# A change to a kernel

A Trainium2 kernel in raw Bass. Each change is traced through the code before it is run; then its result is given, and at the end why.

## The inputs

From the reference program:

~~~python
D_MODEL = 1024
BATCH = 1
SEQ = 256
DEPTH = 1
DEC_BATCH = 8
DEC_SEQ = 4
PAST_LEN = 256
PAGE_SIZE = 128
HEAD_DIM = 64
H_A = 8
HKV_A = 1
G_A = H_A // HKV_A
H_IDX = 8
D_IDX = 64
TOPK_A_MAX = 256
H_B = 8
HKV_B = 2
G_B = H_B // HKV_B
MOBA_BLOCK = 256
TOPK_B = 3
D_FF = 2752
ROPE_THETA = 10000.0
EPS = 1e-6
Q_BLOCK = 128
W_QA = H_A * HEAD_DIM
W_KA = HKV_A * HEAD_DIM
W_VA = HKV_A * HEAD_DIM
W_QI = H_IDX * D_IDX
W_KI = D_IDX
W_WI = H_IDX
W_QB = H_B * HEAD_DIM
W_KB = HKV_B * HEAD_DIM
W_VB = HKV_B * HEAD_DIM
N_IN = W_QA + W_KA + W_VA + W_QI + W_KI + W_WI + W_QB + W_KB + W_VB + 2 * D_MODEL
kernel_name = "hybrid_dsa_moba_macaron_step"
_drawn_inputs = setup_inputs
def setup_inputs(seed: int = 0) -> dict:
    key = jax.random.key(seed)
    ks = jax.random.split(key, 32)
    n_pages = PAST_LEN // PAGE_SIZE
    n_used = DEC_BATCH * n_pages
    n_pool = n_used + n_used // 4
    def nrm(k, shape, scale=1.0):
        return jax.random.normal(k, shape, jnp.float32) * scale
    def gain(k, shape):
        return 1.0 + 0.01 * jax.random.normal(k, shape, jnp.float32)
    page_table = jax.random.permutation(ks[7], n_pool)[:n_used].reshape(DEC_BATCH, n_pages).astype(jnp.int32)
    return {
        "x_prompt": nrm(ks[0], (BATCH, SEQ, D_MODEL)),
        "x_sample": nrm(ks[1], (DEC_BATCH, DEC_SEQ, D_MODEL)),
        "cache_k_a": nrm(ks[2], (DEPTH, n_pool, PAGE_SIZE, HKV_A, HEAD_DIM)),
        "cache_v_a": nrm(ks[3], (DEPTH, n_pool, PAGE_SIZE, HKV_A, HEAD_DIM)),
        "cache_kidx_a": nrm(ks[4], (DEPTH, n_pool, PAGE_SIZE, D_IDX)),
        "cache_k_b": nrm(ks[5], (DEPTH, n_pool, PAGE_SIZE, HKV_B, HEAD_DIM)),
        "cache_v_b": nrm(ks[6], (DEPTH, n_pool, PAGE_SIZE, HKV_B, HEAD_DIM)),
        "page_table": page_table,
        "ffn1_norm": gain(ks[8], (DEPTH, D_MODEL)),
        "ffn1_w_in": nrm(ks[9], (DEPTH, D_MODEL, 2 * D_FF), D_MODEL ** -0.5),
        "ffn1_w_out": nrm(ks[10], (DEPTH, D_FF, D_MODEL), D_FF ** -0.5),
        "mix_norm": gain(ks[11], (DEPTH, D_MODEL)),
        "w_in": nrm(ks[12], (DEPTH, D_MODEL, N_IN), D_MODEL ** -0.5),
        "q_norm_a": gain(ks[13], (DEPTH, HEAD_DIM)),
        "k_norm_a": gain(ks[14], (DEPTH, HEAD_DIM)),
        "q_norm_b": gain(ks[15], (DEPTH, HEAD_DIM)),
        "k_norm_b": gain(ks[16], (DEPTH, HEAD_DIM)),
        "gate_bias": nrm(ks[17], (DEPTH, 2 * D_MODEL), 0.01),
        "w_up_a": nrm(ks[18], (DEPTH, H_A * HEAD_DIM, D_MODEL), (H_A * HEAD_DIM) ** -0.5),
        "w_up_b": nrm(ks[19], (DEPTH, H_B * HEAD_DIM, D_MODEL), (H_B * HEAD_DIM) ** -0.5),
        "w_out": nrm(ks[20], (DEPTH, D_MODEL, D_MODEL), D_MODEL ** -0.5),
        "ffn2_norm": gain(ks[21], (DEPTH, D_MODEL)),
        "ffn2_w_in": nrm(ks[22], (DEPTH, D_MODEL, 2 * D_FF), D_MODEL ** -0.5),
        "ffn2_w_out": nrm(ks[23], (DEPTH, D_FF, D_MODEL), D_FF ** -0.5),
    }
def setup_inputs(seed=0):
    import zlib
    import numpy as np
    out = dict(_drawn_inputs(seed))
    spreads = {}
    factors = {'ffn1_norm': 7.722,
     'mix_norm': 4.898,
     'q_norm_a': 52.953,
     'k_norm_a': 32.371,
     'q_norm_b': 56.998,
     'k_norm_b': 22.032,
     'gate_bias': 64.0,
     'ffn2_norm': 42.088}
    for name, (base, spread) in spreads.items():
        noise = np.random.default_rng([zlib.crc32(name.encode()), seed]).standard_normal(out[name].shape)
        drawn = base * np.exp(spread * noise) if base else spread * noise
        out[name] = __import__('jax').numpy.asarray(drawn.astype(out[name].dtype))
    for name, factor in factors.items():
        out[name] = (out[name] * factor).astype(out[name].dtype)
    return out
~~~

## The kernel

This version passes the check below. Parts that the changes do not touch are left out, as marked.

~~~python
from contextlib import ExitStack
import numpy as np
import concourse.bass as bass
from concourse import mybir
F32 = mybir.dt.float32
F32R = mybir.dt.float32r
BF16 = mybir.dt.bfloat16
I32 = mybir.dt.int32
ALU = mybir.AluOpType
ACT = mybir.ActivationFunctionType
AX = mybir.AxisListType.X
P = 128
EPS = 1e-6
ROPE_THETA = 10000.0
NEG = -float(2.0 ** 100)
TAKEN = -3.0e38
TAKEN_LIMIT = -2.0e38
NP_TOK, N_SEQ, N_NEW = 256, 8, 4
NS_TOK = N_SEQ * N_NEW
N = NP_TOK + NS_TOK
PAST = 256
PAGE = 128
NPG = PAST // PAGE
HD = 64
HEADS = 8
TOPK_PROMPT = NP_TOK // 4
TOPK_SAMPLE = (PAST + N_NEW) // 4
NK_S = PAST + NS_TOK
D = 1024
KB = D // P
DFF = 2752
FB = -(-DFF // P)
FTAIL = DFF - (FB - 1) * P
NR, NU = 6, 4
AHEAD = NU
C_ID, C_BLK, C_ONE = 0, P, 2 * P
C_COS, C_SIN = 3 * P, 3 * P + N
C_CAUSAL = C_SIN + N
C_MASKS = C_CAUSAL + 2 * P
C_EXP = C_MASKS + NK_S
C_EXPT = C_EXP + 2 * P
C_HSEL = C_EXPT + 2 * NS_TOK
C_QSEL = C_HSEL + HEADS
C_ALL = C_QSEL + 2 * 4 * HEADS
IDX, MOBA, DSA = 0, 1, 2
def head_of(kind, block, half):
    return block + 4 * half if kind == MOBA else 2 * block + half
def shape_constants():
    c = np.zeros((P, C_ALL), np.float32)
    half = HD // 2
    inv = (np.float32(ROPE_THETA) ** (-np.arange(half, dtype=np.float32) / np.float32(half))).astype(np.float32)
    pos = np.concatenate([np.arange(NP_TOK), np.tile(PAST + np.arange(N_NEW), N_SEQ)]).astype(np.float32)
    ang = (pos[None, :] * inv[:, None]).astype(np.float32)
    c[:, C_COS:C_COS + N] = np.tile(np.cos(ang), (4, 1))
    c[:, C_SIN:C_SIN + N] = np.tile(np.concatenate([-np.sin(ang), np.sin(ang)]), (2, 1))
    p = np.arange(P)
    c[p, C_ID + p] = 1.0
    c[:, C_BLK:C_BLK + P] = (p[:, None] // HD == p[None, :] // HD) / HD
    c[:, C_ONE:C_ONE + P] = 1.0 / D
    keys = np.arange(2 * P)
    c[:, C_CAUSAL:C_CAUSAL + 2 * P] = np.where(keys[None, :] <= P + p[:, None], 0.0, NEG)
    b, t = np.arange(NS_TOK) // N_NEW, np.arange(NS_TOK) % N_NEW
    c[:NS_TOK, C_MASKS + PAST:C_MASKS + NK_S] = np.where(
        (b[:, None] == b[None, :]) & (t[None, :] <= t[:, None]), 0.0, NEG)
    rb, rh, rt = p // 32, p % 32 // N_NEW, p % N_NEW
    for g in range(2):
        e = (b[:, None] == 4 * g + rb[None, :]) & (t[:, None] == rt[None, :])
        c[:NS_TOK, C_EXP + g * P:C_EXP + (g + 1) * P] = e
        c[:, C_EXPT + g * NS_TOK:C_EXPT + (g + 1) * NS_TOK] = e.T
    c[:, C_HSEL:C_HSEL + HEADS] = rh[:, None] == np.arange(HEADS)[None, :]
    for kind in (MOBA, DSA):
        for m in range(4):
            for half in range(2):
                c[half * HD:(half + 1) * HD, C_QSEL + ((kind - 1) * 4 + m) * HEADS + head_of(kind, m, half)] = 1.0 / HD
    return c
def weight_plan():
# ... lines 77 to 108 left out
    def project(*cols):
        units.append((KB, sum(w for w, _ in cols), [(0, P, 0, KB, sum(w for w, _ in cols[:i]), w, "w_in", 0, at)
                                                    for i, (w, at) in enumerate(cols)]))
# ... lines 112 to 131 left out
    return units, first
def packed_weights(weights):
    units, _ = weight_plan()
    out = np.zeros((len(units), P, KB, P), np.float32)
    for v, (_, _, pieces) in enumerate(units):
        for p0, np_, k0, nk, c0, w, name, r0, s0 in pieces:
            piece = weights[name][r0:r0 + nk * np_, s0:s0 + w].reshape(nk, np_, w)
            out[v, p0:p0 + np_, k0:k0 + nk, c0:c0 + w] = piece.transpose(1, 0, 2)
    return out
U_QI, U_KAI, U_KB, U_VB, U_VW, U_QB, U_QA, U_GATE, U_END = 0, 4, 5, 6, 7, 8, 12, 16, 32
NORMED = [U_KAI, U_KB]
SCALED = NORMED + list(range(U_QB, U_QA + 4))
LAST_QUERY = {U_KB: 0, U_QB + 3: 1, U_QA + 3: 2}
ROTATED = [u for u in range(U_GATE) if u not in (U_VB, U_VW)]
GAIN_OF = {U_KAI: 41, U_KB: 43} | {u: 42 for u in range(U_QB, U_QB + 4)} | {u: 40 for u in range(U_QA, U_QA + 4)}
GAIN_ROWS = 44
T_VB, T_VA, T_WI, T_ALL = 0, 2 * HD, 3 * HD, 3 * HD + HEADS
X_PARTS = ((0, 2), (2, 4), (4, KB))
WARM = 16
Y_PARTS = ((0, 4), (4, 6), (6, 7), (7, KB))
N_STEPS = 24
STEPS_OF_SLOT = {11 + i: [2 * i, 2 * i + 1] for i in range(4)} | {16 + 2 * i: [8 + 2 * i, 9 + 2 * i] for i in range(8)}
TOK_SLOT, SCORE_SLOT = 10, 15
ROT_DELAY = 3
N_ROOTS = 2
POWER_SLOT, EXPAND_SLOT = {13: MOBA, 17: DSA}, {17: MOBA, 21: DSA}
HALF_HD = HD // 2
SEARCH_SLOT, SEARCH_STEPS = 15, 2
def step_kind(m):
    kind, a = divmod(m, 8)
    return (kind, 1, a) if a < 4 else (kind, 0, a - 4) if a < 6 else (kind, 2, a - 6)
def step_heads(form, i):
    return (i % 2, [i - i % 2, i - i % 2 + 1], 2 * P) if form == 1 else (i, [0, 1, 2, 3], P)
def out_group(m):
    kind, form, i = step_kind(m)
    g = (kind - 1) * 3 + {1: 0, 0: 1, 2: 2}[form]
    return g, i == {1: 3, 0: 1, 2: 1}[form]
def build(nc, a, o):
    units, first = weight_plan()
    ctx = ExitStack()
    with ctx:
        sems = {}
        def sem(name):
            sems[name] = ctx.enter_context(nc.semaphore(name))
            return sems[name]
        here = [-(-nc.sbuf_base // 128) * 128]
        def sb(name, shape, dt=F32, at=None):
            size = int(np.prod(shape[1:])) * (2 if dt == BF16 else 4)
            where = here[0] if at is None else at
            t = nc.alloc_sbuf_tensor_at(name, shape, dt, offset=where)
            if at is None:
                here[0] += -(-size // 32) * 32
            return t, where
        def new(name, shape, dt=F32):
            return sb(name, shape, dt)[0]
        raw = new("raw", [P, NR, KB, P])
        whi = new("whi", [P, NU, KB, P], F32R)
        wlo = new("wlo", [P, NU, KB, P], F32R)
        x = new("x", [P, KB, N])
        nhi = new("nhi", [P, KB, N], F32R)
        nlo = new("nlo", [P, KB, N], F32R)
        hhi, at_h = sb("hhi", [P, FB, N], F32R)
        hlo, at_hlo = sb("hlo", [P, FB, N], F32R)
        warm, _ = sb("warm", [P, 512], BF16, at=at_hlo)
        blk = lambda i: at_h + i * N * 4
        sq, _ = sb("sq", [P, KB, N], at=blk(0))
        qi, _ = sb("qi", [P, 4, N], at=blk(0))
        qb, _ = sb("qb", [P, 4, N], at=blk(4))
        qa, _ = sb("qa", [P, 4, N], at=blk(8))
        bhi, _ = sb("bhi", [P, 4, N], F32R, at=blk(0))
        blo, _ = sb("blo", [P, 4, N], F32R, at=blk(12))
        ahi, _ = sb("ahi", [P, 4, N], F32R, at=blk(4))
        alo, _ = sb("alo", [P, 4, N], F32R, at=blk(16))
        gates, _ = sb("gates", [P, 16, N], at=blk(20))
        kv, _ = sb("kv", [P, 5, N], at=blk(36))
        roots, _ = sb("roots", [P, N_ROOTS, N], at=blk(16))
        masksb, _ = sb("masksb", [NS_TOK, NK_S], BF16, at=blk(43))
        expb, _ = sb("expb", [NS_TOK, 2 * P], BF16, at=blk(43) + 2 * NK_S)
        kt, at_kt = sb("kt", [P, 3, N_SEQ, PAST])
        kt_pages = kt[:, :, :, :].rearrange("p c b (j k) -> p c (b j) k", k=PAGE)
        mhi, _ = sb("mhi", [P, KB, N], F32R, at=blk(36))
        mlo, _ = sb("mlo", [P, KB, N], F32R, at=at_kt)
        va_pg = new("va_pg", [P, N_SEQ * NPG, HD])
        vb_pg = new("vb_pg", [P, N_SEQ * NPG, P])
        cst = new("cst", [P, C_ALL])
        gains = new("gains", [P, GAIN_ROWS])
        ptab = new("ptab", [1, N_SEQ * NPG], I32)
        tmp = new("tmp", [P, 2, 1, N])
        act_tmp = new("act_tmp", [P, 2, 1, N])
        rms, ssq = act_tmp[:, 0, 0, :], act_tmp[:, 1, 0, :]
        rstd = new("rstd", [P, N])
        sq_block = (act_tmp[:, 0, 0, :], rstd[:, :])
# ... lines 224 to 248 left out
        ps = [ctx.enter_context(nc.psum_tensor(f"ps{i}", [P, 512], F32)) for i in range(8)]
        zloc = ([qi[:, i, :] for i in range(4)] + [kv[:, i, :] for i in (0, 2, 3, 4)]
                + [qb[:, i, :] for i in range(4)] + [qa[:, i, :] for i in range(4)])
        KT_OF = {IDX: 0, MOBA: 1, DSA: 2}
        Q_OF = {IDX: qi, MOBA: qb, DSA: qa}
        K_OF = {IDX: kv[:, 1, :], MOBA: kv[:, 2, :], DSA: kv[:, 0, :]}
        c_ = lambda at, n, rows_=P: cst[0:rows_, at:at + n]
        raw_in = [sem(f"raw_in{i}") for i in range(NR)]
        (first_in, second_in, consts_in, gains_in, ptab_in, pages_in, out_done) = [sem(s) for s in
            "first_in second_in consts_in gains_in ptab_in pages_in out_done".split()]
        x_in = [sem(f"x_in{i}") for i in range(len(X_PARTS))]
        scaled_gains, masks_ready, warm_ready = [sem(s) for s in "scaled_gains masks_ready warm_ready".split()]
        (squares_ready, ms_done, root_ready, n_hi, n_lo) = [sem(s) for s in
            "squares_ready ms_done root_ready n_hi n_lo".split()]
        w_hi, w_lo, unit_done = [sem(s) for s in "w_hi w_lo unit_done".split()]
        first_hi, first_lo, x_squared, sq_sum, sq_left = [sem(s) for s in
# ... lines 265 to 284 left out
        LOOP_UNITS, LOOP_PAIRS = 12, 6
        KEYS_AFTER = 18
        SWAP_AFTER = 11
        SWAP_INC = 16 * P // HALF_HD
        G_LOOPS = FB // 2 // 3
        G_HEAD = 2
        D_LOOPS = D // P // 4
        FIRST_HALF = KB // 2
        PAGE_DMAS = 16 * 7 * N_SEQ * NPG
        MS_AFTER = (2, 1)
        SQUARES = (1, 2, 3)
        MS_BANK = (7, 0, 7)
        BANKS_FREE = 3
        DOWN_FREE = 3
        UP_A_BANK = (0, 1, 4, 5)
        UP_B_BANK = (6, 7, 2, 3)
        def landed(v):
            return 16 * (v // NR + 1)
        LANDED_A_TURN = 16 * (LOOP_UNITS // NR)
        def x_part(k):
            return next(i for i, (a_, b_) in enumerate(X_PARTS) if a_ <= k < b_)
        def index_among(u, those):
            return those.index(u)
        def sample_columns(ap, kind, s):
            order = "p (b s m t) -> p s m b t" if kind == MOBA else "p (b m s t) -> p s m b t"
            return ap.rearrange(order, b=N_SEQ, m=4, s=2, t=N_NEW)[:, s]
        def z_bank(u):
            return (6, 7, 1, 2)[u] if u < 4 else 6 + u % 2
        def last_of_bank(u):
            return u - 2 if u >= 6 else u - 4
        Q_BANK = {MOBA: 5, DSA: 4}
        index_probs = lambda m: (probs, probsT)[m // 2 % 2][:, m % 2, :]
        def q_scales(m):
            kind, form, i = step_kind(m)
            if form == 2:
                return rcol[:, kind - 1, i:i + 1]
            half, blocks, _ = step_heads(form, i)
            c0 = form * HEADS + head_of(kind, blocks[0], half)
            step = head_of(kind, 1, 0) - head_of(kind, 0, 0)
            return rq_neg[:, kind - 1, c0:c0 + step * (len(blocks) - 1) + 1:step]
        def prompt_mask(kind, form):
            return ((c_(C_CAUSAL, 2 * P) if kind == MOBA else acc1[:]) if form == 1
                    else (c_(C_CAUSAL + P, P) if kind == MOBA else acc0[:]))
        def out_views(t, bank, kind, form):
            if form < 2:
                return [(t[:, :, form * P:(form + 1) * P], bank[:, :].rearrange("p (m q) -> p m q", m=4))]
            halves = [slice(s * HD, (s + 1) * HD) for s in range(2)]
            return [(t[h, :, NP_TOK:N].rearrange("p m (b t) -> p m b t", t=N_NEW),
                     sample_columns(bank[h, 0:2 * P], kind, s)) for s, h in enumerate(halves)]
        block = ctx.enter_context(nc.Block())
        @block.sync
        def _(sp):
            def load_x(i):
                k0, k1 = X_PARTS[i]
                sp.dma_start(x[:, k0:k1, :], a["x"][:, k0:k1, :]).then_inc(x_in[i], 16)
            def load(v, it=None):
                at = 0 if it is None else LOOP_UNITS * it
                if v >= NR:
                    sp.wait_ge(w_hi, v - NR + 1 + at)
                    sp.wait_ge(w_lo, v - NR + 1 + at)
                nk = units[v][0]
                src = a["weights"][v] if it is None else a["weights"][bass.ds(v + at, 1)].rearrange("u p k c -> (u p) k c")
                if v == 0:
                    half = slice(0, FIRST_HALF)
                    sp.dma_start(raw[:, 0, half, :], src[:, half, :]).then_inc(first_in, 16)
                    load_x(0)
                    load_x(1)
                    sp.dma_start(raw[:, 1, half, :], a["weights"][1][:, half, :]).then_inc(second_in, 16)
                    half = slice(FIRST_HALF, KB)
                    sp.dma_start(raw[:, 0, half, :], src[:, half, :]).then_inc(raw_in[0], 16)
                    load_x(2)
                elif v == 1:
                    half = slice(FIRST_HALF, KB)
                    sp.dma_start(raw[:, 1, half, :], src[:, half, :]).then_inc(raw_in[1], 16)
                else:
                    sp.dma_start(raw[:, v % NR, 0:nk, :], src[:, 0:nk, :]).then_inc(raw_in[v % NR], 16)
            def swap_halves(u):
                i = index_among(u, ROTATED)
                if u in SCALED:
                    sp.wait_ge(zg_ready, index_among(u, SCALED) + 1)
                else:
                    sp.wait_ge(z_ready, u + 1)
                if i >= 2:
                    sp.wait_ge(z_final, i - 1)
                for b in range(P // HALF_HD):
                    to = (b ^ 1) * HALF_HD
                    sp.dma_start(rot_tmp[to:to + HALF_HD, i % 2, :],
                                 zloc[u][b * HALF_HD:(b + 1) * HALF_HD]).then_inc(swapped[i % 2], 16)
            for f in (1, 2):
# ... lines 374 to 384 left out
                if f == 1:
                    for v in range(first["P"], first["G2"]):
# ... lines 387 to 389 left out
                        if v - first["P"] == KEYS_AFTER:
                            sp.wait_ge(z_final, index_among(U_KAI, ROTATED) + 1)
                            for half in range(2):
                                sp.dma_start(kv[half * HD:(half + 1) * HD, 1, :], kv[HD:P, 0, :]).then_inc(keys_apart, 16)
                        if v - first["P"] == KEYS_AFTER + 1:
                            sp.wait_ge(keys_apart, 32)
                            sp.dma_start(kv[HD:P, 0, :], kv[0:HD, 0, :]).then_inc(keys_twice, 16)
            for k0, k1 in Y_PARTS:
                sp.wait_ge(down_evac, DOWN_FREE + KB + k1)
                sp.dma_start(o["y"][:, k0:k1, :], x[:, k0:k1, :]).then_inc(out_done, 16)
            sp.wait_ge(out_done, 16 * (5 + len(Y_PARTS)))
        @block.gpsimd
        def _(pool):
            pool_ops = [0]
            def squares(r, ready, base):
                n = pool_ops[0]
                for k in range(KB + 1):
                    if k < KB:
                        pool.wait_ge(ready, base + k + 1)
                        if k >= 3:
                            pool.wait_ge(pool_chain, n + 2 * k - 2)
                        dst = sq_block[k % 2] if k else ssq
                        nc.gpsimd.tensor_tensor(dst, x[:, k, :], x[:, k, :], ALU.mult).then_inc(pool_chain, 1)
                    if k >= 2:
                        pool.wait_ge(pool_chain, n + 2 * k - 2)
                        ins = nc.gpsimd.tensor_tensor(ssq, ssq, sq_block[(k - 1) % 2], ALU.add)
                        ins.then_inc(*((pool_chain, 1) if k < KB else (squares_ready, 1)))
                pool_ops[0] += 2 * KB - 2
# ... lines 418 to 421 left out
            nc.gpsimd.tensor_tensor(sq[:, 0, :], sq[:, 0, :], sq[:, 2, :], ALU.add).then_inc(sq_left, 1)
            nc.gpsimd.dma_start(ptab[:], a["page_table"].rearrange("a b -> (a b)")[None, :]).then_inc(ptab_in, 16)
            pool.wait_ge(ptab_in, 16)
            n_pool = a["cache_v_a"].shape[0]
            with pool.Fori(0, N_SEQ * NPG) as i:
                page = pool.value_load(ptab[0:1, bass.ds(i, 1)], min_val=0, max_val=n_pool - 1)
                at = bass.ds(i, 1)
                for name, dst in (("cache_kidx_a", kt_pages[0:HD, 0, at, :]), ("cache_kidx_a", kt_pages[HD:P, 0, at, :]),
# ... lines 430 to 432 left out
                    nc.gpsimd.dma_start(dst, a[name][bass.ds(page, 1), :, :].rearrange("o p d -> p o d"))\
                        .then_inc(pages_in, 16)
            squares(1, down_evac, DOWN_FREE)
            def sample_queries(kind):
                if kind == IDX:
                    nc.gpsimd.memset(qz[:], 0.0).then_inc(qz_zero, 1)
                    pool.wait_ge(qz_zero, 1)
                for s in range(2):
                    half = slice(s * HD, (s + 1) * HD)
                    dst = sample_columns(qz[half, kind, :], kind, s)
                    src = Q_OF[kind][half, :, NP_TOK:N].rearrange("p m (b t) -> p m b t", t=N_NEW)
                    nc.gpsimd.tensor_copy(dst, src).then_inc(qz_ready, 1)
                    pool.wait_ge(qz_ready, 2 * kind + s + 1)
            for u in range(U_END):
                if u - ROT_DELAY in ROTATED:
# ... lines 448 to 450 left out
                    pool.wait_ge(swapped[i % 2], SWAP_INC * (i // 2 + 1))
                    nc.gpsimd.tensor_tensor(z, z, c_(C_COS, N), ALU.mult).then_inc(rot_cos, 1)
                    pool.wait_ge(rot_cos, i + 1)
                    pool.wait_ge(rot_ready, i + 1)
                    nc.gpsimd.tensor_tensor(z, z, rot_tmp[:, i % 2, :], ALU.add).then_inc(rot_sum if normed_u else z_final, 1)
                    if normed_u:
# ... lines 457 to 459 left out
                        r = HD if u - ROT_DELAY == U_KAI else P
                        nc.gpsimd.tensor_tensor(z[0:r], z[0:r], roots[0:r, n % N_ROOTS, :], ALU.mult).then_inc(z_final, 1)
                    if u - ROT_DELAY in LAST_QUERY:
                        pool.wait_ge(z_final, i + 1)
# ... lines 464 to 474 left out
                    for s in range(2):
                        nc.gpsimd.tensor_copy(va2[:, s * HD:(s + 1) * HD], tok[0:NS_TOK, 2, T_VA:T_WI]).then_inc(va2_ready, 1)
                        pool.wait_ge(va2_ready, s + 1)
            squares(2, o_evac, 0)
        @block.scalar
        def _(act):
            act.dma_start(gains[:], a["gain_cols"]).then_inc(gains_in, 16)
            def split_hi(v, it=0):
                nk, w, _ = units[v]
                act.wait_ge(raw_in[v % NR], landed(v) + LANDED_A_TURN * it)
                if v >= NU:
                    act.wait_ge(unit_done, v - NU + 1 + LOOP_UNITS * it)
                nc.scalar.activation(whi[:, v % NU, 0:nk, 0:w], raw[:, v % NR, 0:nk, 0:w], ACT.Copy)\
                    .then_inc(w_hi, 1)
            def first_split_hi(v, half):
                act.wait_ge(raw_in[v] if half else (first_in, second_in)[v], 16)
                ks = slice(half * FIRST_HALF, (half + 1) * FIRST_HALF)
                nc.scalar.activation(whi[:, v, ks, :], raw[:, v, ks, :], ACT.Copy).then_inc(w_hi if half else first_hi, 1)
            def square(k):
                nc.scalar.activation(sq[:, k, :], x[:, k, :], ACT.Square).then_inc(x_squared, 1)
            preloads = [0]
            act.wait_ge(masks_ready, 1)
            def preload(function):
                c = 5 + preloads[0]
                preloads[0] += 1
                nc.scalar.activation(eps_col[:, c:c + 1], eps_col[:, 0:1], function)
            def root(r):
                act.wait_ge(ms_done, r + 1)
                nc.scalar.activation(rms, ps[MS_BANK[r]][:, 0:N], ACT.Sqrt, bias=eps_col[:, 0:1]).then_inc(root_ready, 1)
            def norm_hi(r, k, it=0):
                if r == 0:
                    act.wait_ge(x_in[x_part(k)], 16)
                elif r == 1:
                    act.wait_ge(down_evac, DOWN_FREE + k + 1 + 4 * it)
                else:
                    act.wait_ge(o_evac, k + 1)
                at = slice(k, k + 1) if isinstance(it, int) else bass.ds(4 * it + k, 1)
                g = slice(KB * r + k, KB * r + k + 1) if isinstance(it, int) else bass.ds(4 * it + KB * r + k, 1)
                nc.scalar.activation(nhi[:, at, :], x[:, at, :], ACT.Copy, scale=gains[:, g]).then_inc(n_hi, 1)
            preload(ACT.Copy)
            first_split_hi(0, 0)
            act.wait_ge(gains_in, 16)
            for k in range(KB):
                norm_hi(0, k)
                if k == FIRST_HALF - 1:
                    first_split_hi(1, 0)
                    first_split_hi(0, 1)
            act.dma_start(cst[:], a["constants"]).then_inc(consts_in, 16)
            first_split_hi(1, 1)
            for v in (2, 3):
                split_hi(v)
                for k in range(4 * (v - 2), 4 * (v - 1)):
                    square(k)
# ... lines 528 to 551 left out
            def gate_up(f):
                for p in range(G_HEAD):
                    pair(f, p)
                with act.Fori(0, G_LOOPS) as it:
                    for p in range(G_HEAD, G_HEAD + LOOP_PAIRS):
                        pair(f, p, it)
                for p in range(G_HEAD + G_LOOPS * LOOP_PAIRS, FB):
                    pair(f, p)
            def down_turn(it):
                v0 = first["D1"]
                for j in range(LOOP_UNITS):
                    if j % 6 >= 4:
                        norm_hi(1, 2 * (j // 6) + j % 6 - 4, it)
                    split_hi(v0 + j + AHEAD, it)
# ... lines 566 to 601 left out
            def outputs_hi(m):
                if m >= 8 and out_group(m)[1]:
                    g = out_group(m)[0]
                    kind, form, _ = step_kind(m)
                    act.wait_ge(pv_done, m - 8 + 1)
                    dst_t = bhi if kind == MOBA else ahi
                    for dst, src in out_views(dst_t, ps[5 - g % 2], kind, form):
                        ins = nc.scalar.activation(dst, src, ACT.Copy)
                    ins.then_inc(out_hi, 1)
            for u in range(U_END):
# ... lines 612 to 616 left out
                if u == TOK_SLOT:
# ... lines 618 to 623 left out
                    for name, b, w in (("k_a", 0, HD), ("kidx", 1, HD), ("k_b", 2, P), ("v_b", 3, P), ("v_a", 4, HD)):
                        act.dma_start(o[name], kv[0:w, b, :]).then_inc(out_done, 16)
                split_hi(vp + u + AHEAD)
                for m in STEPS_OF_SLOT.get(u, []):
# ... lines 628 to 639 left out
                if u in SCALED:
# ... lines 641 to 647 left out
                    r = HD if u == U_KAI else P
                    nc.scalar.activation(z[0:r], z[0:r], ACT.Copy, scale=gains[0:r, GAIN_OF[u]:GAIN_OF[u] + 1]).then_inc(zg_ready, 1)
            evict(N_STEPS - 2)
            evict(N_STEPS - 1)
            preload(ACT.Sigmoid)
            vu = first["U"]
            def gate(j):
                for b in (j, 8 + j):
                    act.wait_ge(z_ready, U_GATE + b + 1)
                    nc.scalar.activation(gates[:, b, :], gates[:, b, :], ACT.Sigmoid,
                                         bias=gains[:, 24 + b:25 + b]).then_inc(sig_ready, 1)
            gate(0)
            outputs_hi(N_STEPS - 1)
            gate(1)
            gate(2)
            gate(3)
            act.wait_ge(out_done, 16 * 5)
            for j in range(8):
                split_hi(vu + j + AHEAD)
# ... lines 667 to 680 left out
        def _(dve):
            chained = [0]
            def link(ins):
                chained[0] += 1
                ins.then_inc(dve_chain, 1)
                dve.wait_ge(dve_chain, chained[0])
            def split_lo(v, it=0):
                nk, w, _ = units[v]
                dve.wait_ge(w_hi, v + 1 + LOOP_UNITS * it)
                nc.vector.tensor_tensor(wlo[:, v % NU, 0:nk, 0:w], raw[:, v % NR, 0:nk, 0:w],
                                        whi[:, v % NU, 0:nk, 0:w].bitcast(F32), ALU.subtract).then_inc(w_lo, 1)
            def first_split_lo(v, half):
                if half:
                    dve.wait_ge(w_hi, v + 1)
                else:
                    dve.wait_ge(first_hi, v + 1)
                ks = slice(half * FIRST_HALF, (half + 1) * FIRST_HALF)
                nc.vector.tensor_tensor(wlo[:, v, ks, :], raw[:, v, ks, :], whi[:, v, ks, :].bitcast(F32),
                                        ALU.subtract).then_inc(w_lo if half else first_lo, 1)
            nc.vector.memset(warm[:], 1.0).then_inc(warm_ready, 1)
            nc.vector.memset(eps_col[:, 0:1], EPS).then_inc(masks_ready, 1)
            nc.vector.memset(eps_col[:, 3:4], -0.5).then_inc(minus_half, 1)
            nc.vector.memset(eps_col[:, 1:2], 0.0).then_inc(pair_free, BANKS_FREE)
            nc.vector.memset(eps_col[:, 2:3], 0.0).then_inc(down_evac, DOWN_FREE)
            dve.wait_ge(gains_in, 16)
            for c in (40, 42):
                nc.vector.tensor_scalar(gains[:, c:c + 1], gains[:, c:c + 1], HD ** -0.5, None, ALU.mult).then_inc(scaled_gains, 1)
            def norm_lo(r, k, it=0):
                dve.wait_ge(n_hi, KB * r + k + 1 + 4 * it)
                at = slice(k, k + 1) if isinstance(it, int) else bass.ds(4 * it + k, 1)
                g = slice(KB * r + k, KB * r + k + 1) if isinstance(it, int) else bass.ds(4 * it + KB * r + k, 1)
                nc.vector.scalar_tensor_tensor(nlo[:, at, :], x[:, at, :], gains[:, g], nhi[:, at, :].bitcast(F32),
                                               ALU.mult, ALU.subtract).then_inc(n_lo, 1)
            def inverse_rms(r):
                dve.wait_ge(root_ready, r + 1)
                link(nc.vector.reciprocal(rstd[:], rms))
            first_split_lo(0, 0)
            for k in range(KB):
                norm_lo(0, k)
                if k == FIRST_HALF - 1:
                    first_split_lo(1, 0)
                    first_split_lo(0, 1)
            first_split_lo(1, 1)
            for v in (2, 3):
                split_lo(v)
            for k in (4, 6):
                dve.wait_ge(x_squared, k + 2)
                link(nc.vector.tensor_tensor(sq[:, k, :], sq[:, k, :], sq[:, k + 1, :], ALU.add))
            link(nc.vector.tensor_tensor(sq[:, 4, :], sq[:, 4, :], sq[:, 6, :], ALU.add))
            dve.wait_ge(sq_left, 1)
            nc.vector.tensor_tensor(sq[:, 0, :], sq[:, 0, :], sq[:, 4, :], ALU.add).then_inc(squares_ready, 1)
            dve.wait_ge(consts_in, 16)
            def pair(f, p, it=0):
                v = first[f"G{f}"] + 2 * p + 1
# ... lines 735 to 747 left out
                nc.vector.tensor_tensor(act_tmp[0:w, p % 2, 0, :], bank[0:w, 0:N], rstd[0:w, :],
                                        ALU.mult).then_inc(gate_scaled, 1)
                if gp >= 2:
                    dve.wait_ge(h_lo, gp - 1 + LOOP_PAIRS * it)
                nc.vector.tensor_tensor(tmp[0:w, p % 2, 0, :], up_bank[up, 0:N], rstd[up, :],
                                        ALU.mult).then_inc(pair_free, 1)
                if p not in (0, 1, FB - 2):
                    split_lo(v - 1 + AHEAD, it)
                dve.wait_ge(silu_done, gp + 1 + LOOP_PAIRS * it)
                dve.wait_ge(pair_free, gp + 1 + BANKS_FREE + LOOP_PAIRS * it)
                nc.vector.tensor_tensor(tmp[0:w, p % 2, 0, :], act_tmp[0:w, p % 2, 0, :], tmp[0:w, p % 2, 0, :],
                                        ALU.mult).then_inc(prod_ready, 1)
                if p not in (0, FB - 2, FB - 1):
                    split_lo(v + AHEAD, it)
# ... lines 762 to 766 left out
            def gate_up(f):
                for p in range(G_HEAD):
                    pair(f, p)
                with dve.Fori(0, G_LOOPS) as it:
                    for p in range(G_HEAD, G_HEAD + LOOP_PAIRS):
                        pair(f, p, it)
                for p in range(G_HEAD + G_LOOPS * LOOP_PAIRS, FB):
                    pair(f, p)
# ... lines 775 to 800 left out
            def search_step(c):
                for work, rounds, final, mask, last_count in searches:
                    r = work.shape[0]
                    if 0 <= c < rounds:
                        link(nc.vector.max(best[0:r, :], work[:]))
                        if c == rounds - 1 and last_count:
                            link(nc.vector.memset(best[0:r, last_count:8], TAKEN))
                        link(nc.vector.match_replace(work[:], best[0:r, :], work[:], TAKEN))
                    if c == rounds:
                        link(nc.vector.tensor_scalar(work[:], work[:], TAKEN_LIMIT, NEG, ALU.is_gt, ALU.mult))
                        nc.vector.tensor_tensor(final[:], work[:], mask, ALU.add).then_inc(sel_ready, 1)
                    c -= rounds + 1
# ... lines 813 to 865 left out
            def outputs_lo(m):
                if m >= 8 and out_group(m)[1]:
                    g = out_group(m)[0]
                    kind, form, _ = step_kind(m)
                    dve.wait_ge(out_hi, g + 1)
                    if g == 3:
                        dve.wait_ge(z_final, len(ROTATED))
                    lo_t, hi_t = (blo, bhi) if kind == MOBA else (alo, ahi)
                    for (dst, src), (hi, _) in zip(out_views(lo_t, ps[5 - g % 2], kind, form),
                                                   out_views(hi_t, ps[5 - g % 2], kind, form)):
                        ins = nc.vector.tensor_tensor(dst, src, hi.bitcast(F32), ALU.subtract)
                    ins.then_inc(out_lo, 1)
            def key_inverse_rms(u):
                i = index_among(u, NORMED)
                dve.wait_ge(zroot_ready, i + 1)
                nc.vector.reciprocal(roots[:, i % N_ROOTS, :], roots[:, i % N_ROOTS, :]).then_inc(zrstd_ready, 1)
            for u in range(U_END):
# ... lines 883 to 920 left out
                if u - ROT_DELAY in ROTATED:
                    i = index_among(u - ROT_DELAY, ROTATED)
                    dve.wait_ge(swapped[i % 2], SWAP_INC * (i // 2 + 1))
                    nc.vector.tensor_tensor(rot_tmp[:, i % 2, :], rot_tmp[:, i % 2, :], c_(C_SIN, N), ALU.mult).then_inc(rot_ready, 1)
                for m in late:
                    attend_late(m)
                if u - 1 == U_KAI:
                    key_inverse_rms(U_KAI)
                if u == TOK_SLOT:
                    dve.wait_ge(tok_ready, 3)
                    nc.vector.tensor_scalar(wi_p[:], tok[:, 0:2, T_WI:T_ALL], HEADS ** -0.5, HD ** -0.5,
                                            ALU.mult, ALU.mult).then_inc(wi_ready, 1)
                    dve.wait_ge(wi_ready, 1)
                    dve.wait_ge(wexp_ps, 1)
# ... lines 935 to 938 left out
                    for g in range(2):
                        nc.vector.tensor_scalar(wexp[:, g, :], c_(C_EXPT + g * NS_TOK, NS_TOK), wcol[:, g:g + 1], None,
                                                ALU.mult).then_inc(wexp_ready, 1)
            vu = first["U"]
            def merged_lo(j):
                dve.wait_ge(m_hi, j + 1)
                nc.vector.tensor_tensor(mlo[:, j, :], tmp[:, j % 2, 0, :], mhi[:, j, :].bitcast(F32), ALU.subtract).then_inc(m_lo, 1)
            def gate_b(j):
                dve.wait_ge(sig_ready, 2 * j + 2)
                dve.wait_ge(up_b_done, j + 1)
                nc.vector.tensor_tensor(gates[:, 8 + j, :], gates[:, 8 + j, :], ps[UP_B_BANK[j % 4]][:, 0:N],
                                        ALU.mult).then_inc(b_gated, 1)
            gate_b(0)
            outputs_lo(N_STEPS - 1)
# ... lines 953 to 955 left out
            for j in range(8):
                dve.wait_ge(unit_done, vu + j + 1)
                nc.vector.tensor_tensor(gates[:, j, :], gates[:, j, :], ps[UP_A_BANK[j % 4]][:, 0:N],
                                        ALU.mult).then_inc(a_gated, 1)
                dve.wait_ge(a_gated, j + 1)
                dve.wait_ge(b_gated, j + 1)
# ... lines 962 to 982 left out
        def _(pe):
            def unit(v, out, xs, it=0, kl=None, start=True, stop=True, x_sem=None, x_base=0, done=None):
                nk, w, _ = units[v]
                if v < 2:
# ... lines 987 to 1000 left out
                if done is not False:
                    ins.then_inc(unit_done if done is None else done, 1)
            def tail_block(v, out):
                last = units[v][0] - 1
                nc.tensor.matmul(out[:, 0:N], whi[:, v % NU, last, :], hhi[:, FB - 1, :], start=False, stop=False)
                nc.tensor.matmul(out[:, 0:N], wlo[:, v % NU, last, :], hhi[:, FB - 1, :],
                                 start=False, stop=True).then_inc(unit_done, 1)
            ident = c_(C_ID, P)
            pe.wait_ge(warm_ready, 1)
            for _ in range(WARM):
                nc.tensor.matmul(ps[MS_BANK[0]][:, :], warm[:, 0:P], warm[:], start=True, stop=True)
            def mean_square(r):
                if r == 0:
                    pe.wait_ge(consts_in, 16)
                pe.wait_ge(squares_ready, SQUARES[r])
                nc.tensor.matmul(ps[MS_BANK[r]][:, 0:N], c_(C_ONE, P), sq[:, 0, :] if r == 0 else ssq,
                                 start=True, stop=True).then_inc(ms_done, 1)
            normed = lambda k: (nhi[:, k, :], nlo[:, k, :], P)
            def two_units(v, outs, cut, x_base, between=None):
                for g in range(2):
                    unit(v + g, outs[g], normed, kl=range(cut), done=False, x_sem=n_lo, x_base=x_base)
                if between is not None:
                    mean_square(between)
                for g in range(2):
                    unit(v + g, outs[g], normed, kl=range(cut, KB), start=False, x_sem=n_lo, x_base=x_base)
            def pair(f, p, it=0, r=None):
                v = first[f"G{f}"] + 2 * p
                pe.wait_ge(pair_free, (f - 1) * FB + p + 1 + LOOP_PAIRS * it)
# ... lines 1029 to 1038 left out
            def gate_up(f, r):
                for p in range(G_HEAD):
                    pair(f, p, r=r if p == 0 else None)
                with pe.Fori(0, G_LOOPS) as it:
                    for p in range(G_HEAD, G_HEAD + LOOP_PAIRS):
                        pair(f, p, it)
                v = first[f"G{f}"] + 2 * (FB - 2)
                for i, (p, g) in enumerate(((FB - 2, 0), (FB - 1, 0), (FB - 2, 1))):
                    if g == 0:
                        pe.wait_ge(pair_free, (f - 1) * FB + p + 1)
                    unit(v + i, ps[2 * (p % 3) + g], normed)
            def down_turn(f, it, q0=0):
                v = first[f"D{f}"] + 6 * q0
                for q in range(2):
                    pe.wait_ge(down_evac, KB * (f - 1) + 2 * (q0 + q) + DOWN_FREE - 2 + 4 * it)
                    for t in range(3):
                        pe.wait_ge(h_lo, (f - 1) * FB + min(FB, KB * (t + 1)))
                        for m in range(2):
                            hidden = lambda k, t=t: (hhi[:, KB * t + k, :], hlo[:, KB * t + k, :], P)
                            unit(v + 6 * q + 2 * t + m, ps[(6, 4)[q] + m], hidden, it, start=t == 0, stop=t == 2,
                                 kl=range(KB if t < 2 else FB - 1 - 2 * KB), done=None if t < 2 else False)
                            if t == 2:
                                tail_block(v + 6 * q + 2 * t + m, ps[(6, 4)[q] + m])
# ... lines 1062 to 1064 left out
            def logits(m):
# ... lines 1066 to 1075 left out
                if form == 2:
                    pe.wait_ge(qz_ready, 2 * (kind + 1))
                    pe.wait_ge(pages_in, PAGE_DMAS)
                if m == 8:
                    pe.wait_ge(masks_ready, 3)
# ... lines 1081 to 1110 left out
            def sample_scores():
                pe.wait_ge(wexp_ready, 2)
                for g in range(2):
                    pe.wait_ge(soft_done, 6 + g + 1)
                    nc.tensor.matmul(ps[3][0:NS_TOK, 0:NK_S], wexp[:, g, :], index_probs(6 + g)[:, 0:NK_S],
                                     start=g == 0, stop=g == 1).then_inc(score_ps, 1)
# ... lines 1117 to 1177 left out
            for u in range(U_END):
# ... lines 1179 to 1215 left out
                if u - 1 in NORMED:
                    i = index_among(u - 1, NORMED)
                    pe.wait_ge(zsq_ready, i + 1)
                    if i:
                        pe.wait_ge(zroot_ready, i)
                    nc.tensor.matmul(ps[5][:, 0:N], c_(C_BLK, P), act_tmp[:, i % 2, 0, :], start=True, stop=True).then_inc(zms_done, 1)
                if u == TOK_SLOT:
                    pe.wait_ge(tok_ready, 3)
# ... lines 1224 to 1263 left out
WIDE_GAINS = "ffn1_norm mix_norm ffn2_norm gate_bias".split()
HEAD_GAINS = "q_norm_a k_norm_a q_norm_b k_norm_b".split()
LAYER_WEIGHTS = "ffn1_w_in ffn1_w_out w_in w_up_a w_up_b w_out ffn2_w_in ffn2_w_out".split()
def kernel(**inputs):
    import concourse.bacc as bacc
    from concourse.bass_utils import run_bass_kernel_spmd
    nc = bacc.Bacc("TRN2", target_bir_lowering=False, num_devices=1)
    get = lambda name: np.asarray(inputs[name])
    laid = {"weights": packed_weights({n: get(n)[0] for n in LAYER_WEIGHTS})}
    tokens = np.concatenate([get("x_prompt").reshape(NP_TOK, D), get("x_sample").reshape(NS_TOK, D)])
    laid["x"] = tokens.reshape(N, KB, P).transpose(2, 1, 0)
    rows = [get(n).reshape(-1, P) for n in WIDE_GAINS] + [np.tile(get(n).reshape(1, HD), (1, 2)) for n in HEAD_GAINS]
    laid["gain_cols"] = np.concatenate(rows).T
    laid["constants"] = shape_constants()
    laid["page_table"] = get("page_table")
    pool = get("cache_k_a").shape[1]
    laid["cache_k_a"] = get("cache_k_a").reshape(pool, PAGE, HD).transpose(0, 2, 1)
    laid["cache_kidx_a"] = get("cache_kidx_a").reshape(pool, PAGE, HD).transpose(0, 2, 1)
    laid["cache_k_b"] = get("cache_k_b").reshape(pool, PAGE, 2 * HD).transpose(0, 2, 1)
# ... lines 1283 to 1285 left out
    a = {n: nc.dram_tensor(f"in_{n}", v.shape, mybir.dt.from_np(v.dtype), kind="ExternalInput").ap()
         for n, v in laid.items()}
    o = {"y": nc.dram_tensor("out_y", (P, KB, N), F32, kind="ExternalOutput").ap()}
    for name, w in (("k_a", HD), ("v_a", HD), ("kidx", HD), ("k_b", P), ("v_b", P)):
        o[name] = nc.dram_tensor(f"out_{name}", (w, N), F32, kind="ExternalOutput").ap()
# ... lines 1291 to 1293 left out
    new = {n: r[f"out_{n}"].T for n in ("k_a", "v_a", "kidx", "k_b", "v_b")}
# ... lines 1295 to 1299 left out
~~~

## The check

Each version is built for the chip and then run in the instruction-level simulator with its race detector on. The run must end, and the outputs must be finite and agree with the reference within bounds. A version can fail by a data race, a semaphore race, a deadlock, NaN or inf, wrong values, a read of memory that it has not written, or a refusal by the build. The simulator fills memory that was never written with NaN and refuses most reads of bytes that still belong to an earlier tile.

## Change 1, to the kernel above

~~~diff
--- before.py
+++ after.py
@@ -146,8 +146,9 @@
 GAIN_OF = {U_KAI: 41, U_KB: 43} | {u: 42 for u in range(U_QB, U_QB + 4)} | {u: 40 for u in range(U_QA, U_QA + 4)}
 GAIN_ROWS = 44
 T_VB, T_VA, T_WI, T_ALL = 0, 2 * HD, 3 * HD, 3 * HD + HEADS
-X_PARTS = ((0, 2), (2, 4), (4, KB))
-WARM = 16
+X_PARTS = ((0, 4), (4, KB))
+GAIN_PAD = 128
+WARM = 20
 Y_PARTS = ((0, 4), (4, 6), (6, 7), (7, KB))
 N_STEPS = 24
 STEPS_OF_SLOT = {11 + i: [2 * i, 2 * i + 1] for i in range(4)} | {16 + 2 * i: [8 + 2 * i, 9 + 2 * i] for i in range(8)}
@@ -187,12 +188,14 @@
         raw = new("raw", [P, NR, KB, P])
         whi = new("whi", [P, NU, KB, P], F32R)
         wlo = new("wlo", [P, NU, KB, P], F32R)
-        x = new("x", [P, KB, N])
+        xg, at_x = sb("xg", [P, GAIN_PAD + KB * N])
+        gains, _ = sb("gains", [P, GAIN_PAD], at=at_x)
+        x, _ = sb("x", [P, KB, N], at=at_x + 4 * GAIN_PAD)
         nhi = new("nhi", [P, KB, N], F32R)
         nlo = new("nlo", [P, KB, N], F32R)
         hhi, at_h = sb("hhi", [P, FB, N], F32R)
         hlo, at_hlo = sb("hlo", [P, FB, N], F32R)
-        warm, _ = sb("warm", [P, 512], BF16, at=at_hlo)
+        warm, _ = sb("warm", [P, 256], BF16, at=at_hlo)
         blk = lambda i: at_h + i * N * 4
         sq, _ = sb("sq", [P, KB, N], at=blk(0))
         qi, _ = sb("qi", [P, 4, N], at=blk(0))
@@ -214,7 +217,6 @@
         va_pg = new("va_pg", [P, N_SEQ * NPG, HD])
         vb_pg = new("vb_pg", [P, N_SEQ * NPG, P])
         cst = new("cst", [P, C_ALL])
-        gains = new("gains", [P, GAIN_ROWS])
         ptab = new("ptab", [1, N_SEQ * NPG], I32)
         tmp = new("tmp", [P, 2, 1, N])
         act_tmp = new("act_tmp", [P, 2, 1, N])
@@ -254,8 +256,8 @@
         K_OF = {IDX: kv[:, 1, :], MOBA: kv[:, 2, :], DSA: kv[:, 0, :]}
         c_ = lambda at, n, rows_=P: cst[0:rows_, at:at + n]
         raw_in = [sem(f"raw_in{i}") for i in range(NR)]
-        (first_in, second_in, consts_in, gains_in, ptab_in, pages_in, out_done) = [sem(s) for s in
-            "first_in second_in consts_in gains_in ptab_in pages_in out_done".split()]
+        (first_in, second_in, consts_in, ptab_in, pages_in, out_done) = [sem(s) for s in
+            "first_in second_in consts_in ptab_in pages_in out_done".split()]
         x_in = [sem(f"x_in{i}") for i in range(len(X_PARTS))]
         scaled_gains, masks_ready, warm_ready = [sem(s) for s in "scaled_gains masks_ready warm_ready".split()]
         (squares_ready, ms_done, root_ready, n_hi, n_lo) = [sem(s) for s in
@@ -291,7 +293,7 @@
         D_LOOPS = D // P // 4
         FIRST_HALF = KB // 2
         PAGE_DMAS = 16 * 7 * N_SEQ * NPG
-        MS_AFTER = (2, 1)
+        MS_AFTER = (3, 1)
         SQUARES = (1, 2, 3)
         MS_BANK = (7, 0, 7)
         BANKS_FREE = 3
@@ -335,8 +337,8 @@
         @block.sync
         def _(sp):
             def load_x(i):
-                k0, k1 = X_PARTS[i]
-                sp.dma_start(x[:, k0:k1, :], a["x"][:, k0:k1, :]).then_inc(x_in[i], 16)
+                k0, k1 = (0 if k == 0 else GAIN_PAD + k * N for k in X_PARTS[i])
+                sp.dma_start(xg[:, k0:k1], a["gains_x"][:, k0:k1]).then_inc(x_in[i], 16)
             def load(v, it=None):
                 at = 0 if it is None else LOOP_UNITS * it
                 if v >= NR:
@@ -348,11 +350,10 @@
                     half = slice(0, FIRST_HALF)
                     sp.dma_start(raw[:, 0, half, :], src[:, half, :]).then_inc(first_in, 16)
                     load_x(0)
+                    sp.dma_start(raw[:, 1, half, :], a["weights"][1][:, half, :]).then_inc(second_in, 16)
                     load_x(1)
-                    sp.dma_start(raw[:, 1, half, :], a["weights"][1][:, half, :]).then_inc(second_in, 16)
                     half = slice(FIRST_HALF, KB)
                     sp.dma_start(raw[:, 0, half, :], src[:, half, :]).then_inc(raw_in[0], 16)
-                    load_x(2)
                 elif v == 1:
                     half = slice(FIRST_HALF, KB)
                     sp.dma_start(raw[:, 1, half, :], src[:, half, :]).then_inc(raw_in[1], 16)
@@ -478,7 +479,6 @@
             squares(2, o_evac, 0)
         @block.scalar
         def _(act):
-            act.dma_start(gains[:], a["gain_cols"]).then_inc(gains_in, 16)
             def split_hi(v, it=0):
                 nk, w, _ = units[v]
                 act.wait_ge(raw_in[v % NR], landed(v) + LANDED_A_TURN * it)
@@ -513,11 +513,11 @@
                 nc.scalar.activation(nhi[:, at, :], x[:, at, :], ACT.Copy, scale=gains[:, g]).then_inc(n_hi, 1)
             preload(ACT.Copy)
             first_split_hi(0, 0)
-            act.wait_ge(gains_in, 16)
             for k in range(KB):
                 norm_hi(0, k)
                 if k == FIRST_HALF - 1:
                     first_split_hi(1, 0)
+                if k == FIRST_HALF + 1:
                     first_split_hi(0, 1)
             act.dma_start(cst[:], a["constants"]).then_inc(consts_in, 16)
             first_split_hi(1, 1)
@@ -702,9 +702,6 @@
             nc.vector.memset(eps_col[:, 3:4], -0.5).then_inc(minus_half, 1)
             nc.vector.memset(eps_col[:, 1:2], 0.0).then_inc(pair_free, BANKS_FREE)
             nc.vector.memset(eps_col[:, 2:3], 0.0).then_inc(down_evac, DOWN_FREE)
-            dve.wait_ge(gains_in, 16)
-            for c in (40, 42):
-                nc.vector.tensor_scalar(gains[:, c:c + 1], gains[:, c:c + 1], HD ** -0.5, None, ALU.mult).then_inc(scaled_gains, 1)
             def norm_lo(r, k, it=0):
                 dve.wait_ge(n_hi, KB * r + k + 1 + 4 * it)
                 at = slice(k, k + 1) if isinstance(it, int) else bass.ds(4 * it + k, 1)
@@ -719,8 +716,11 @@
                 norm_lo(0, k)
                 if k == FIRST_HALF - 1:
                     first_split_lo(1, 0)
+                if k == FIRST_HALF + 1:
                     first_split_lo(0, 1)
             first_split_lo(1, 1)
+            for c in (40, 42):
+                nc.vector.tensor_scalar(gains[:, c:c + 1], gains[:, c:c + 1], HD ** -0.5, None, ALU.mult).then_inc(scaled_gains, 1)
             for v in (2, 3):
                 split_lo(v)
             for k in (4, 6):
@@ -1008,7 +1008,7 @@
             ident = c_(C_ID, P)
             pe.wait_ge(warm_ready, 1)
             for _ in range(WARM):
-                nc.tensor.matmul(ps[MS_BANK[0]][:, :], warm[:, 0:P], warm[:], start=True, stop=True)
+                nc.tensor.matmul(ps[MS_BANK[0]][:, 0:256], warm[:, 0:P], warm[:], start=True, stop=True)
             def mean_square(r):
                 if r == 0:
                     pe.wait_ge(consts_in, 16)
@@ -1271,9 +1271,10 @@
     get = lambda name: np.asarray(inputs[name])
     laid = {"weights": packed_weights({n: get(n)[0] for n in LAYER_WEIGHTS})}
     tokens = np.concatenate([get("x_prompt").reshape(NP_TOK, D), get("x_sample").reshape(NS_TOK, D)])
-    laid["x"] = tokens.reshape(N, KB, P).transpose(2, 1, 0)
     rows = [get(n).reshape(-1, P) for n in WIDE_GAINS] + [np.tile(get(n).reshape(1, HD), (1, 2)) for n in HEAD_GAINS]
-    laid["gain_cols"] = np.concatenate(rows).T
+    laid["gains_x"] = np.zeros((P, GAIN_PAD + KB * N), np.float32)
+    laid["gains_x"][:, 0:GAIN_ROWS] = np.concatenate(rows).T
+    laid["gains_x"][:, GAIN_PAD:] = tokens.reshape(N, KB, P).transpose(2, 1, 0).reshape(P, KB * N)
     laid["constants"] = shape_constants()
     laid["page_table"] = get("page_table")
     pool = get("cache_k_a").shape[1]
~~~

### Trace

1. Hunks, in order.
   - `X_PARTS` goes to two parts, `GAIN_PAD = 128` is new, and `WARM` goes from 16 to 20.
   - A buffer `xg` of 128 + KB*N words holds `gains` and `x` as aliases. `warm` shrinks to 256 columns.
   - The old `gains` allocation and semaphore `gains_in` go. `MS_AFTER` goes from (2, 1) to (3, 1).
   - `load_x` reads `gains_x` into `xg`. The SP load order changes and `load_x(2)` goes.
   - ACT loses its gains DMA and its `gains_in` wait, and `first_split_hi(0, 1)` moves two blocks later.
   - DVE loses its `gains_in` wait. The scaling of columns 40 and 42 moves after `first_split_lo(1, 1)`, and `first_split_lo(0, 1)` moves two blocks later.
   - Warm matmuls write `ps[7][:, 0:256]`. The host packs `gains_x`.

2. Aliases and ranges. N = 256 + 32 = 288, so `xg` has 128 + 8*288 = 2432 words.
   - `x` starts at `at_x + 4 * GAIN_PAD`, 512 bytes in, and takes 2304 words. It ends exactly at the end of `xg`.
   - `load_x(0)` with parts (0, 4) gives 0 and 128 + 1152 = 1280. `load_x(1)` with (4, 8) gives 1280 and 2432. They leave no gap or overlap.
   - The first brings the gains and x blocks 0..3, the second blocks 4..7.
   - Could the generator shift block 0? `0 if k == 0` only ever meets the lower bound of part 0, so it is right there.

3. Host layout.
   - The gain rows are 8 + 8 + 8 + 16 + 4 = 44, so the transposed array is (128, 44) and fits `[:, 0:GAIN_ROWS]`.
   - The tokens become `(P, KB, N)` and are flattened to `(P, KB*N)`, k-major, which matches `x[:, k, :]` at word 128 + 288k.
   - The rest of the gains is zero, not unwritten. The values agree with the old `x` and `gain_cols`.

4. Who orders reads of `gains` and `x` after the merged DMA? Two waits on `gains_in` are gone.
   - ACT: `norm_hi(0, 0)` waits `x_in[x_part(0)]` at 16, and x_part(0) = 0. That DMA carries the gains as well.
   - For k = 3 the part is 0. For k = 4 the part is 1, and k = 7 likewise.
   - The one operation before the first norm is `first_split_hi(0, 0)`, which reads only `raw`.
   - Sixteen is the full increment of one DMA on its own semaphore. The Trainium skill's page on DMA says only the full 16 means all data landed.

5. The same for DVE, which waits on no x semaphore.
   - `norm_lo(0, 0)` waits `n_hi` at 1, incremented by an ACT activation behind its wait for `x_in[0]`. The gains come in by the same chain as x.
   - For k = 4, `n_hi` at 5 comes after ACT's wait for `x_in[1]`.
   - The moved scaling sits after all eight `norm_lo`, so the DMA write of columns 40 and 42 is ordered before it.

6. Could the moved scaling collide with an ACT read?
   - In round 0 ACT reads columns 0..7, disjoint from 40 and 42.
   - Its `norm_hi` reads at register-held columns belong to round 1, behind `down_evac` counts above the initial `DOWN_FREE`. DVE posts those after the scaling, if `down_evac` is posted by DVE in the left-out part as in its printed memset.
   - Readers of 40 and 42 are the `SCALED` units late in the projection. No printed line waits on `scaled_gains`; part of the lines of these units is left out. The increments still total 2, on the same semaphore and engine.
   - The two scalings touch different columns, so neither reads the other's result.

7. Order of the halves. By hand:
   - ACT: split(0,0), norms 0..3, split(1,0), norms 4, 5, split(0,1), norms 6, 7, constants DMA, split(1,1), then split 2 and 3.
   - `first_hi` counts v0 then v1, and `w_hi` counts v0 then v1 then 2, 3. DVE runs the same order.
   - `first_split_lo(1, 0)` waits `first_hi` at 2, already reachable after ACT norm 3. `first_split_lo(0, 1)` waits `w_hi` at 1, posted after ACT norm 5.
   - DVE at that point has asked for `n_hi` up to 6, which ACT posts before split(0,1). No cycle arises.
   - The SP loads of x and units 0 and 1 carry no waits, so their new order cannot block.

8. `x_in` now has two elements, and `x_part` returns 0 or 1 for every k from 0 to 7. No printed line indexes a third. Printed lines hold no remaining `gains_in`, `a["x"]` or `a["gain_cols"]`. The left-out parts cannot be checked for names.

9. `MS_AFTER[0]` = 3. Its use is in left-out lines.
   - `mean_square` is printed as called between the two cuts of `two_units`, and `gate_up` hands `r` only to pair 0. If the value is the cut, the k ranges are 0..2 and 3..7, covering 8 blocks once.
   - Can `mean_square(0)` deadlock? It needs `consts_in` and `squares_ready` at 1. These depend on the ACT squares, splits of units 2 and 3 (below `NU`, so no `unit_done` wait), Pool and DVE sums. None printed waits on PE.
   - Unless the number counts whole pairs past the free banks, which the signature does not suggest, it is safe.

10. Warm matmuls.
    - The stationary operand is `warm[:, 0:128]`, the moving one is 256 bf16 columns, and the output is 256 fp32 columns, 1 KiB inside one bank. The shapes agree.
    - The memset writes the whole smaller tile, and PE waits `warm_ready`.
    - Columns 256..287 of bank 7 are no longer written by the warm loop. Does `root(0)` read them stale? `mean_square(0)` writes `[:, 0:N]` with `start=True` first, and `root` waits `ms_done`.
    - `warm` overlies `hlo`, first written after PE matmuls of pair 0, which follow the warm ones in PE order. The skill's PSUM page says matmuls complete in program order.

11. Space. The old gains took 192 bytes and the new pad takes 512, so growth is 320 bytes. The printed buffers come to about 186 KB of about 213 KB. The rest is left out, so the total cannot be formed, and the growth is small.

12. Weighing. No printed line gives a fault. The riskiest new access is the read of `gains` with `gains_in` gone. It closes with `act.wait_ge(x_in[x_part(k)], 16)` on ACT, and for DVE with `dve.wait_ge(n_hi, ...)`. What remains open is the hidden use of `MS_AFTER` and hidden names. The forecast is that the version passes.

Verdict before the run: it passes the check (chance of passing: 90 in 100).

### Result

The version read memory that it had not written, or went out of bounds.

~~~text
RuntimeError: Attempt to read data for sbuf tensor x_54 (id: 11) accessed memory that's potentially conflicting with
  - xg_52 (line 182, 
~~~

## Trying a fix

The message is about the read tensor `x_54`: its bytes conflict with `xg_52`; the rest of the line is cut. Change 1 allocates three tensors over one space: `xg`, then `gains` at `at_x`, then `x` at `at_x + 4 * GAIN_PAD`. `load_x(0)` writes words 0 to 1279 through `xg`, and after `x_in[0]` reaches 16, `norm_hi(0, 0)` reads words 128 to 415 through `x`. The wait orders the bytes, but they belong to `xg`, and nothing was written through `x`. The read of `gains` has the same slip. A repair must make writer and readers name one tensor. Views of `xg` do so for every reader, printed or not, and keep the merged DMA. Other printed overlays, `warm` among them, are written under their own names.

~~~diff
--- before.py
+++ after.py
@@ -189,7 +189,7 @@
         whi = new("whi", [P, NU, KB, P], F32R)
         wlo = new("wlo", [P, NU, KB, P], F32R)
-        xg, at_x = sb("xg", [P, GAIN_PAD + KB * N])
-        gains, _ = sb("gains", [P, GAIN_PAD], at=at_x)
-        x, _ = sb("x", [P, KB, N], at=at_x + 4 * GAIN_PAD)
+        xg = new("xg", [P, GAIN_PAD + KB * N])
+        gains = xg[:, 0:GAIN_PAD]
+        x = xg[:, GAIN_PAD:GAIN_PAD + KB * N].rearrange("p (k n) -> p k n", k=KB)
         nhi = new("nhi", [P, KB, N], F32R)
         nlo = new("nlo", [P, KB, N], F32R)
~~~

Both names now resolve to `xg`, so the bytes written by `load_x` are the bytes read, at the same addresses: 128 words of gains, then 8 blocks of 288. The size and all semaphore counts stay. The new risk is slicing a view again, with `bass.ds` too; `kt_pages` and `zloc` already slice views, and `kt_pages` does so with `bass.ds`. A left-out use that needs a tensor, or a fault hidden behind the first such as the `MS_AFTER` use, remains possible but less likely. Chance of passing: 87 in 100.

The patched version passed the check.

The run confirms that views of `xg` satisfy the check; the patched version was not run on a chip. Instructions and addresses are unchanged, so the patch only quiets the check, and it gives up nothing of the change. The pass tests no single hunk, such as `MS_AFTER`, alone. That the "Other printed overlays" are written "under their own names" is partly a guess: the writes of `masksb` and `expb`, for example, lie in left-out lines.

## Why change 1 failed

The checker ties bytes to the tensor that wrote them, and refuses most reads through a second allocation even when address and value are right. The rule comes from the check's statement about bytes that still belong to an earlier tile, and from the message. Before the change, `x` and `gains` were separate allocations, each filled under its own name: `x` by three DMAs, `gains` by one.

A chip sees only addresses. `act.wait_ge(x_in[x_part(k)], 16)` waits for the full increment, which the skill's DMA page says means all data landed. In the printed code only the checker objects; this is not run on a chip.

The trace in hindsight. Step 2 went wrong. It saw that "`x` starts at `at_x + 4 * GAIN_PAD`", added up the ranges, and asked only whether the bytes coincide. It took for granted that an alias may be read under a name other than the writer's. Steps 4 and 5 settled when the bytes land, never whose they are. Step 4 also called `first_split_hi(0, 0)` "the one operation before the first norm", which is false: `preload(ACT.Copy)` comes before it. That one reads `eps_col`, so the ordering of `gains` and `x` is not affected. Step 12's "No printed line gives a fault" is therefore false: the three allocations and `load_x` are printed.

Printed lines also held a pattern to compare with. The older overlays `sq` and `warm` are each written under the name that is later read, such as `memset(warm[:], 1.0)` before the matmuls on `warm`.

Step 10's claim that `hlo` is first written after pair 0's matmuls was asserted without a quoted wait. The sizes in steps 2, 3 and 11 recount correctly, with a growth of 320 bytes. The patched version keeps those sizes.

To carry over. When a change overlays SBUF tensors at one address, check that each read uses the tensor under which the bytes were last written; a slice or rearranged view of one allocation keeps that ownership, a second allocation at the same offset does not.
